# A change to a kernel

A Trainium2 kernel in raw Bass. Each change is traced through the code before it is run; then its result is given, and at the end why.

## The inputs

From the reference program:

~~~python
D_MODEL = 1024
BATCH = 1
SEQ = 2048
DEPTH = 1
DEC_BATCH = 8
DEC_SEQ = 8
PAST_LEN = 1024
PAGE_SIZE = 128
DILATED_GROUPS = ((128, 1), (512, 4), (2048, 16))
N_GROUPS = 3
HEADS_PER_GROUP = 4
HEAD_DIM_A = 64
N_HEADS_A = N_GROUPS * HEADS_PER_GROUP
WIDTH_A = N_HEADS_A * HEAD_DIM_A
STEPS_BACK = 128
A_BLOCK = 128
N_HEADS_B = 6
HEAD_DIM_B = 128
WIDTH_B = N_HEADS_B * HEAD_DIM_B
CONV_WIDTH = 4
CONV_DIM = 3 * WIDTH_B
GDN_CHUNK = 64
COL_QA = 0
COL_KA = COL_QA + WIDTH_A
COL_VA = COL_KA + WIDTH_A
COL_ZA = COL_VA + WIDTH_A
COL_QKVB = COL_ZA + WIDTH_A
COL_ZB = COL_QKVB + CONV_DIM
COL_AB = COL_ZB + WIDTH_B
COL_BB = COL_AB + N_HEADS_B
COL_GA = COL_BB + N_HEADS_B
COL_GB = COL_GA + D_MODEL
IN_WIDTH = COL_GB + D_MODEL
DEEPNORM_ALPHA = (2 * DEPTH) ** 0.25
DEEPNORM_BETA = (8 * DEPTH) ** -0.25
LN_EPS = 1e-5
RMS_EPS = 1e-6
kernel_name = 'dilated_swa_gated_deltanet_hybrid_step'
_drawn_inputs = setup_inputs
def setup_inputs(seed: int = 0) -> dict:
    key = jax.random.key(seed)
    ks = jax.random.split(key, 21)
    f32 = jnp.float32
    nrm = lambda k, shape, s: jax.random.normal(k, shape, f32) * s
    win_len = [min(w, PAST_LEN) for (w, _) in DILATED_GROUPS]
    win_shape = lambda L: (DEPTH, DEC_BATCH, L, 2, HEADS_PER_GROUP, HEAD_DIM_A)
    dt = jnp.exp(jax.random.uniform(ks[14], (DEPTH, N_HEADS_B), f32, np.log(1e-3), np.log(1e-1)))
    return {
        'x_prompt': nrm(ks[0], (BATCH, SEQ, D_MODEL), 1.0),
        'x_sample': nrm(ks[1], (DEC_BATCH, DEC_SEQ, D_MODEL), 1.0),
        'c_prompt': nrm(ks[2], (BATCH, D_MODEL), 1.0),
        'c_sample': nrm(ks[3], (DEC_BATCH, D_MODEL), 1.0),
        'cache_win1': nrm(ks[4], win_shape(win_len[0]), 1.0),
        'cache_win2': nrm(ks[5], win_shape(win_len[1]), 1.0),
        'cache_win3': nrm(ks[6], win_shape(win_len[2]), 1.0),
        'state_gdn': nrm(ks[7], (DEPTH, DEC_BATCH, N_HEADS_B, HEAD_DIM_B, HEAD_DIM_B), 0.2),
        'state_conv': nrm(ks[8], (DEPTH, DEC_BATCH, CONV_WIDTH - 1, CONV_DIM), 1.0),
        'w_ada': nrm(ks[9], (DEPTH, D_MODEL, 3 * D_MODEL), 0.5 * D_MODEL ** -0.5),
        'b_ada': nrm(ks[10], (DEPTH, 3 * D_MODEL), 0.01),
        'w_in': nrm(ks[11], (DEPTH, D_MODEL, IN_WIDTH), D_MODEL ** -0.5),
        'conv_w': nrm(ks[12], (DEPTH, CONV_WIDTH, CONV_DIM), CONV_WIDTH ** -0.5),
        'a_log': jnp.log(jax.random.uniform(ks[13], (DEPTH, N_HEADS_B), f32, 1.0, 16.0)),
        'dt_bias': dt + jnp.log(-jnp.expm1(-dt)),
        'gdn_norm': 1.0 + nrm(ks[15], (DEPTH, HEAD_DIM_B), 0.02),
        'w_out_a': nrm(ks[16], (DEPTH, WIDTH_A, D_MODEL), WIDTH_A ** -0.5),
        'w_out_b': nrm(ks[17], (DEPTH, WIDTH_B, D_MODEL), WIDTH_B ** -0.5),
        'w_o': nrm(ks[18], (DEPTH, D_MODEL, D_MODEL), DEEPNORM_BETA * D_MODEL ** -0.5),
        'ln_g': 1.0 + nrm(ks[19], (DEPTH, D_MODEL), 0.02),
        'ln_b': nrm(ks[20], (DEPTH, D_MODEL), 0.02),
    }
def setup_inputs(seed=0):
    import zlib
    import numpy as np
    out = dict(_drawn_inputs(seed))
    spreads = {}
    factors = {'cache_win1': 8.0,
     'cache_win2': 8.0,
     'cache_win3': 8.0,
     'gdn_norm': 8.0,
     'w_out_a': 4.192,
     'ln_g': 2.839,
     'ln_b': 2.949}
    for name, (base, spread) in spreads.items():
        noise = np.random.default_rng([zlib.crc32(name.encode()), seed]).standard_normal(out[name].shape)
        drawn = base * np.exp(spread * noise) if base else spread * noise
        out[name] = __import__('jax').numpy.asarray(drawn.astype(out[name].dtype))
    for name, factor in factors.items():
        out[name] = (out[name] * factor).astype(out[name].dtype)
    return out
~~~

## The kernel

This version passes the check below. Parts that the changes do not touch are left out, as marked.

~~~python
from contextlib import ExitStack
import numpy as np
import concourse.bass as bass
from concourse import mybir
F32 = mybir.dt.float32
F32R = mybir.dt.float32r
ALU = mybir.AluOpType
ACT = mybir.ActivationFunctionType
AX = mybir.AxisListType
P = 128
D = 1024
KT = D // P
SEQ = 2048
NSEQ, TS = 8, 8
SAMP = NSEQ * TS
# ... lines 16 to 18 left out
NG = len(GROUPS)
HPG, DH = 4, 64
GW = HPG * DH
WA = NG * GW
NHB, DB = 6, 128
# ... lines 24 to 32 left out
NBLK = SEQ // P
# ... lines 34 to 39 left out
EXT = TAPS - 1 + TS
# ... lines 41 to 54 left out
SS = SAMP // 2
HS = NSEQ // 2
# ... lines 57 to 69 left out
S_PRE, S_SAMP = TAPS - 1, TAPS - 1 + PT
S_W = S_SAMP + NSEQ * EXT
def modulate_and_project(nc, t, sc, ab, g_last, head):
    with ExitStack() as ctx:
        sb = lambda name, shape, dt=F32, where=ctx: where.enter_context(nc.sbuf_tensor(name, shape, dt))
        sem = t["sem"]
# ... lines 76 to 112 left out
        c_sb, b_ss, ident = sb("ada_c", [P, KT, NC]), sb("ada_b_ss", [P, 2 * KT]), sb("ada_ident", [P, P])
        mods = sb("ada_mods", [P, 2 * KT, NC])
        bank = [ctx.enter_context(nc.psum_tensor(f"ps_f{b}", [P, 512], F32)) for b in range(8)]
        SETS, D_BANK, N_BANK = (bank[0:3], bank[3:6]), bank[6], bank[7]
# ... lines 117 to 119 left out
        cleared, silu_done, ada_done, row_put, turned, mod_ready = (sem(n) for n in ("ada_cleared", "silu_done", "ada_done", "ada_row_put", "ada_turned", "mod_ready"))
        of = lambda name, keys: {k: sem(f"{name}_{k[0]}_{k[1]}") for k in keys}
        READ = [(s, m) for s in range(2) for m in ("11", "12", "21", "22")] + [(0, "21v")]
# ... lines 123 to 515 left out
        def _(dve):
# ... lines 517 to 521 left out
            def weigh(q, name):
                b11, b21, b12, b22 = sources(q)
                dve.wait_ge(raw_in[q % 2], 16 * (q // 2 + 1))
                if name == "T1":
                    dve.wait_ge(w_lo_done[0], q + 1)
                    put(dve.tensor_tensor(b11, b12, b11, ALU.subtract), T1)
                elif name == "T3":
                    dve.wait_ge(T1, q + 1)
                    put(dve.tensor_tensor(b12, b22, b12, ALU.subtract), T3)
                elif name == "T2":
                    dve.wait_ge(T1, q + 1)
                    if q:
                        dve.wait_ge(full[3], units(q - 1))
                    if q == NPAIR:
                        wait_value(dve, len(VB) - 1)
                    put(dve.tensor_tensor(w_sum[:, :], b22, b11, ALU.subtract), T2)
                else:
                    dve.wait_ge(w_lo_done[1], q + 1)
                    dve.wait_ge(T2, q + 1)
                    put(dve.tensor_tensor(b21, b21, w_sum[:, :], ALU.subtract), N4)
# ... lines 542 to 580 left out
            def add(q, u, h, j):
# ... lines 582 to 600 left out
                if m < n:
                    left, right = left[:, m:n], right[:, m:n]
                    if is_conv(q):
                        dst = x[:, S_SAMP:S_W].rearrange("p (s e) -> p s e", e=EXT)[:, HS * h:HS * (h + 1), S_PRE:]
                        left, right = (y.rearrange("p (s e) -> p s e", e=TS) for y in (left, right))
                    else:
                        dst = x[:, S_SAMP + SS * h:S_SAMP + SS * (h + 1)]
# ... lines 608 to 780 left out
        def _(pool):
# ... lines 782 to 787 left out
            def store(q):
                s, n = of_pass(q), SPAN[of_pass(q)]
                dst = t[dict(q="q_d", k="k_T", z="z_d", g="g_d")[kind(q)]]
# ... lines 791 to 835 left out
PAIR = 2 * DH
NP_ = HPG // 2
NPT = NG * NP_
MASKED = -1.0e30
HEAD = 4 * P
def first_pair(nc, t, scope):
    sb = lambda name, shape, where=scope: where.enter_context(nc.sbuf_tensor(name, shape, F32))
    pair = dict(causal_T=sb("causal_T", [P, P]), sub_w=sb("sub_w0", [NSUB, SUB // 2, SUB]))
    with ExitStack() as early:
        pair.update(tri=sb("tri_incl", [P, 2, P], early), same=sb("same", [P, 2, P], early), norm_rows=sb("norm_in", [NHB * NBLK, 2, P], early))
# ... lines 846 to 852 stand in the diff
def system_blocks(t, c, UA, s):
    rows = lambda a: slice(SUB * a, SUB * (a + 1))
# ... lines 855 to 860 left out
def eliminate(dve, u, w, prod, step, p, i):
    n, m, done = i // 2 + 1, PIVOTS - i, SUB_STEPS * p + steps_before(i)
    sets = [slice(s, n, 2) for s in range(min(n, 2))]
    for s, rows in enumerate(sets):
# ... lines 865 to 867 left out
        dve.tensor_tensor(prod[:, rows, 0:m], u[:, i:i + 1, i + 1:].broadcast_to(some), w[:, rows, i:i + 1].broadcast_to(some), ALU.mult).then_inc(step, 1)
# ... lines 869 to 871 left out
def head_places(nc, coef_shape):
# ... lines 873 to 877 left out
        head.update(bias=sb("bias_p", [P, NG, HPG, 2 * P]), ident=sb("ident_a", [P, P]))
    head.update(qk_in=nc.alloc_semaphore(name="head_qk_in"), v_in=nc.alloc_semaphore(name="head_v_in"),
# ... lines 880 to 887 left out
def sample_inputs(nc, t, scope, pair, first):
    sb = lambda where, name, shape: where.enter_context(nc.sbuf_tensor(name, shape, F32))
    with ExitStack() as early:
        pair.update(UA=sb(early, "UA_first", [P, 2, NHB, 2, P]), G_in=sb(early, "G_first", [P, 2, NHB, P]),
                    ET=sb(early, "ET_first", [P, 2, NHB, P]), xkq=sb(early, "xkq_first", [P, 4, NHB, 2, P]),
                    xv=sb(early, "xv_first", [P, 2, NHB, P]))
    late = dict(kc=sb(scope, "kc", [P, NSEQ, NP_, CACHED]), q_in=sb(scope, "q_s", [P, NPT, SAMP]),
                k_new=sb(scope, "k_new", [P, NPT, SAMP]), v_new=sb(scope, "v_new", [SAMP, NG, GW]),
                bias=sb(scope, "bias_s", [P, 2, KEYS]), ident=sb(scope, "ident_s", [P, P]),
                q_bd=sb(scope, "q_bd_s", [P, NPT, NSEQ, HPG, TS]))
    late.update(dt_b=sb(scope, "dt_b", [P, NHB]), a_log=sb(scope, "a_log", [P, NHB]))
    words = lambda x: int(np.prod(x.shape[1:]))
    sb(scope, "first_rest", [P, sum(words(first[name]) for name in ('q', 'k', 'v')) - sum(map(words, late.values()))])
    sem = t["sem"]
    late.update(k_in=[sem(f"kc_in{a}") for a in range(2)], small_in=sem("small_in_s"), put=sem("q_put_s"))
    return late
def attend_prompt(nc, t, first, late, pair, g_last):
    with ExitStack() as ctx:
        sb = lambda name, shape, dt=F32: ctx.enter_context(nc.sbuf_tensor(name, shape, dt))
        pb = lambda name, shape: ctx.enter_context(nc.psum_tensor(name, shape, F32))
        sem = t["sem"]
# ... lines 909 to 914 left out
        bias, ident = first["bias"], first["ident"]
# ... lines 916 to 918 left out
        probs_T = sb("probs_T", [P, NP_, 4, P])
# ... lines 920 to 923 left out
        ps_t = [pb(f"ps_t{p}", [P, 4, P]) for p in range(NP_)]
        ps_o = pb("ps_o", [P, NP_, P])
# ... lines 926 to 934 left out
        t_full = [sem(f"t_full{p}") for p in range(NP_)]
        t_read = [sem(f"t_read{p}") for p in range(NP_)]
        row_stored = [sem(f"row_stored{g}") for g in range(NG)]
        stats_stored = sem("stats_stored")
        late.update(rows_out=row_stored, stats_out=stats_stored)
# ... lines 940 to 1041 left out
        def _(pool):
# ... lines 1043 to 1046 left out
            for p in range(NP_):
                for h in range(2):
                    half = slice(DH * h, DH * (h + 1))
# ... lines 1050 to 1054 left out
        def _(pe):
            pe.wait_ge(first_in[0], 32)
            def score(x):
                for p in range(NP_):
                    if x.after(1):
                        pe.wait_ge(s_read[p], 2 * x.u)
                    for h in range(2):
                        half = slice(DH * h, DH * (h + 1))
# ... lines 1063 to 1076 left out
            def weigh(x):
                if x.after(1):
                    pe.wait_ge(o_read, x.u)
                for p in range(NP_):
                    pe.wait_ge(t_read[p], x.u + 1)
                    for b in range(x.kb):
                        for h in range(2):
                            v = v_sb[x.g][:, x.b - (x.kb - 1) + b, DH * (2 * p + h):DH * (2 * p + h + 1)]
                            last = pe.matmul(ps_o[DH * h:DH * (h + 1), p, :], v, probs_T[:, p, 2 * h + b, :],
                                             start=b == 0, stop=b == x.kb - 1, tile_position=(0, DH * h))
                last.then_inc(o_full, 1)
# ... lines 1088 to 1106 left out
        def turn(eng, copy, p, x):
# ... lines 1108 to 1110 left out
            src, dst = ps_t[p][:, :, :], probs_T[:, p, :, :]
            if x.kb == 1:
                src, dst = ps_t[p][:, 0:4:2, :], probs_T[:, p, 0:4:2, :]
            copy(dst, src).then_inc(t_read[p], 1)
        @block.vector
        def _(dve):
            dve.wait_ge(g_last, 32)
            dve.wait_ge(bias0_in, 16)
            def maxima(x):
                for p in range(NP_):
                    dve.wait_ge(s_full[p], x.u + 1)
                    if x.after(2):
                        dve.wait_ge(exp_done[p], 2 * (x.u - 1))
                    if x.after(1):
                        dve.wait_ge(stat_put, x.u)
                    dve.memset(turnstile[:, p:p + 1], 0.0)
                    for h in range(2):
                        head = 2 * p + h
                        off = 2 * P - P * x.kb
                        dve.tensor_tensor_reduce(out=scores[:, x.slot, p, h, 0:P * x.kb], in0=ps_s[p][h][:, 0:P * x.kb],
                                                 in1=bias[:, x.g, head, off:], scale=DH ** -0.5, scalar=-3.0e38, op0=ALU.add,
                                                 op1=ALU.max, accum_out=top[:, head:head + 1]).then_inc(s_read[p], 1)
                for p in range(NP_):
                    dve.wait_ge(s_read[p], 2 * (x.u + 1))
                dve.tensor_scalar(neg[:, x.slot, :], top[:, :], -1.0, None, ALU.mult).then_inc(neg_put, 1)
                dve.tensor_scalar(stats[:, x.g, x.b:x.b + 1, 0:HPG], top[:, :].unsqueeze(1), -1.0, None,
                                  ALU.mult).then_inc(stat_put, 1)
# ... lines 1138 to 1155 left out
        def _(act):
            def exps(x):
                act.wait_ge(neg_put, x.u + 1)
                for p in range(NP_):
                    if x.after(2):
                        act.wait_ge(t_full[p], x.u - 1)
                    for h in range(2):
                        head = 2 * p + h
                        act.activation(probs[:, x.slot, p, h, 0:P * x.kb], scores[:, x.slot, p, h, 0:P * x.kb], ACT.Exp,
                                       bias=neg[:, x.slot, head:head + 1],
                                       accum_out=stats[:, x.g, x.b:x.b + 1, HPG + head]).then_inc(exp_done[p], 1)
            def step(nxt, now, prev):
                if prev:
                    turn(act, lambda o, i: act.activation(o, i, ACT.Copy), 1, prev)
# ... lines 1170 to 1173 left out
KT_C = CACHED // P
HALF = NSEQ // 2
QR = HPG * TS
NEWC = NG * SAMP
BANKS = [P + NEWC, KEPT[1]] + [512] * (KEPT[2] // 512)
# ... lines 1179 to 1184 stand in the diff
        sb = lambda name, shape, dt=F32: ctx.enter_context(nc.sbuf_tensor(name, shape, dt))
        pb = lambda name, shape: ctx.enter_context(nc.psum_tensor(name, shape, F32))
        sem = t["sem"]
        kc, k_new, v_new, bias, ident, q_bd = (late[n] for n in ("kc", "k_new", "v_new", "bias", "ident", "q_bd"))
        k_in, small_in, q_put = late["k_in"], late["small_in"], late["put"]
        vc = sb("vc", [P, NSEQ, KT_C, GW])
        probs = sb("probs_s", [P, KEYS])
        probs_T = sb("probs_T_s", [P, KT_C, P])
        new_T = sb("new_T_s", [SAMP, NG, P])
# ... lines 1194 to 1197 left out
        att = sb("att_s", [P, NPT, SAMP])
        o_rows = sb("o_rows_s", [P, WA])
        dt_b, a_log, tri, same, rows = late["dt_b"], late["a_log"], pair["tri"], pair["same"], pair["norm_rows"]
# ... lines 1201 to 1204 left out
        UA, G_in, ET, xkq = (pair[n] for n in ("UA", "G_in", "ET", "xkq"))
        gram, masked, G_used, E_done, u_out = (pair[n] for n in ("gram", "masked", "G_used", "E_done", "u_out"))
        g_c = sb("g_c", [P, NBLK, NHB])
        ps_s = [pb(f"ps_ss{b}", [P, 512]) for b in range(len(BANKS))]
        ps_t = [pb(f"ps_st{b}", [P, 4, P]) for b in range(2)]
        ps_o = pb("ps_so", [P, 2 * 512])
        ps_g = pb("ps_G", [P, 512])
# ... lines 1212 to 1218 stand in the diff
        row_put, row_out = sem("g_row_put"), sem("g_row_out")
        W = NHB * NBLK
        AT_SS = 2 * NB * NHB
# ... lines 1222 to 1227 stand in the diff
        over = lambda s: s.unsqueeze(1).broadcast_to([P, NB, NHB])
        block = ctx.enter_context(nc.Block(name="attend_samples"))
        ROUNDS = [list(range(r, min(r + 4, KT_C))) for r in range(0, KT_C, 4)] + ["new"]
# ... lines 1231 to 1234 left out
        def _(sp):
# ... lines 1236 to 1240 left out
            sp.wait_ge(scored, 1)
            load_kq(0), load_kq(1)
            for c in range(2):
                sp.wait_ge(masked, 3 * c + 3)
                for dst, src in system_blocks(t, c, UA[:, c], 0):
                    sp.dma_start(dst, src).then_inc(u_out[0], 16)
            for s in range(2):
                sp.wait_ge(u_out[s], 64)
            sp.dma_start(pair["sub_u"][0:NSUB // 2], system_of(t, 0)).then_inc(pair["sub_in"][0], 16)
            sp.wait_ge(scored, 2)
# ... lines 1251 to 1262 stand in the diff
            pool.wait_ge(late["stats_out"], 16 * 6)
            for g in range(NG):
                pool.wait_ge(late["rows_out"][g], 16 * 4)
            for s in range(HALF):
# ... lines 1267 to 1276 stand in the diff
                pool.wait_ge(masked, 3 * c + 3)
                for dst, src in system_blocks(t, c, UA[:, c], 1):
                    pool.dma_start(dst, src).then_inc(u_out[1], 16)
            for s in range(2):
                pool.wait_ge(u_out[s], 64)
            pool.dma_start(pair["sub_u"][NSUB // 2:], system_of(t, 0)).then_inc(pair["sub_in"][1], 16)
        @block.tensor
        def _(pe):
            pe.wait_ge(q_put, 1 + 4 * NG)
            def score(a):
                pe.wait_ge(k_in[a], 16 * HALF)
# ... lines 1288 to 1301 left out
                last.then_inc(scored, 1)
            def turn(a):
                pe.wait_ge(softened, a + 1)
                if a:
                    pe.wait_ge(att_put, 4)
                for r, tiles in enumerate(ROUNDS):
                    u = len(ROUNDS) * a + r
                    if u >= 2:
# ... lines 1310 to 1315 stand in the diff
                    else:
# ... lines 1317 to 1323 stand in the diff
                    pe.wait_ge(o_put, 1)
                for g in range(NG):
                    cols = slice(GW * g, GW * (g + 1))
                    pe.matmul(ps_o[:, cols], new_T[:, g, :], v_new[:, g, :], start=True, stop=False)
                    for k in range(tile0[g], tile0[g + 1]):
# ... lines 1329 to 1336 stand in the diff
                for p in range(NP_):
                    for g in range(NG):
                        at = GW * g + PAIR * p
                        last = pe.transpose(ps_t[p][:, g, :], o_rows[:, at:at + PAIR], ident[:, :])
                last.then_inc(o_turned, 1)
            def turn_norms():
                pe.wait_ge(norm_in, 16 * NHB)
                for z in range(2):
                    last = pe.transpose(ss[:, z].rearrange("p f b -> p (f b)"), rows[:, z, :], ident[0:W, 0:W])
                last.then_inc(turned_norms, 1)
            def add_up():
                pe.wait_ge(loaded, 64)
                pe.wait_ge(v, 5)
                for n, m in enumerate((tri, same)):
                    pe.matmul(sums(n, *prompt).rearrange("p (b h) -> p b h", h=NHB), m[:, 0, :], c["g"][:, 0:NBLK], start=True, stop=True)
# ... lines 1352 to 1357 stand in the diff
                    if c:
                        pe.wait_ge(masked, u + 1)
                    else:
                        pe.wait_ge(maxed, 2)
                    for h in (2 * u, 2 * u + 1):
                        last = pe.matmul(ps_s[u][:, 256 * (h % 2):256 * (h % 2 + 1)], xkq[:, c, h, 0, :],
                                         xkq[:, c, h, :, :].rearrange("p a n -> p (a n)"), start=True, stop=True)
                    last.then_inc(gram, 1)
            score(0)
            add_up()
            turn_norms()
# ... lines 1369 to 1376 stand in the diff
            turn_back(1)
        @block.vector
        def _(dve):
            n = [0]
            def link(ins):
                n[0] += 1
                ins.then_inc(chain, 1)
                dve.wait_ge(chain, n[0])
            def maxima(a):
                dve.wait_ge(small_in, 80)
                dve.wait_ge(scored, a + 1)
                if a:
                    dve.wait_ge(t_full, len(ROUNDS))
                at = 0
                for b, w in enumerate(BANKS):
                    ins = dve.tensor_tensor_reduce(out=probs[:, at:at + w], in0=ps_s[b][:, 0:w], in1=bias[:, a, at:at + w],
                                                   scale=1.0, scalar=-3.0e38, op0=ALU.add, op1=ALU.max,
                                                   accum_out=top[:, b:b + 1])
                    at += w
                    if b < len(BANKS) - 1:
                        link(ins)
                ins.then_inc(maxed, 1)
                dve.wait_ge(maxed, a + 1)
                dve.tensor_reduce(neg[:, :], top[:, :], AX.X, ALU.max, negate=True).then_inc(neg_done, 1)
            def shares(a):
# ... lines 1402 to 1431 stand in the diff
                ins.then_inc(v, 1)
                dve.wait_ge(v, l[0])
            def polished(ins):
                m[0] += 1
                ins.then_inc(polish, 1)
# ... lines 1437 to 1443 left out
            def steps_of_g():
# ... lines 1445 to 1449 left out
                dve.tensor_copy(g_c[:, :, :], c["g"][:, 0:NBLK]).then_inc(g_flat, 1)
# ... lines 1451 to 1463 left out
            def sums_of_g():
# ... lines 1465 to 1467 left out
                for rows_, bl in (prompt, sample):
# ... lines 1469 to 1471 left out
                    if bl.start == 0:
                        dve.tensor_tensor(c["log_c_G"][:, bl], log_c[:, 0].rearrange("p h b -> p b h"), G, ALU.subtract)
# ... lines 1474 to 1476 left out
            def products():
                dve.wait_ge(a_done, 8)
# ... lines 1479 to 1488 stand in the diff
                    dve.wait_ge(gram, 3 * c + u + 1)
                    two = slice(2 * u, 2 * u + 2)
                    dve.tensor_tensor(UA[:, c, two], ps_s[u][:, :].rearrange("p (h a n) -> p h a n", h=2, a=2),
                                      ET[:, c, two].unsqueeze(2).broadcast_to([P, 2, 2, P]), ALU.mult).then_inc(masked, 1)
            def solve(piece):
                if piece == 0:
                    for s in range(2):
                        dve.wait_ge(pair["sub_in"][s], 16)
                    dve.wait_ge(pair["sub_ready"], 16)
                for i in range(4 * piece, 4 * piece + 4):
                    eliminate(dve, pair["sub_u"], pair["sub_w"], sub_prod, pair["sub_step"], 0, i)
# ... lines 1500 to 1502 left out
            maxima(0)
            rows_of_G()
# ... lines 1505 to 1520 stand in the diff
            def link(ins):
                n[0] += 1
                ins.then_inc(a_done, 1)
                act.wait_ge(a_done, n[0])
            def exps(a):
# ... lines 1526 to 1528 left out
                act.activation(probs[:, :], probs[:, :], ACT.Exp, bias=neg[:, :], accum_out=den[:, :]).then_inc(exped, 1)
# ... lines 1530 to 1539 left out
            act.activation(rn[:, :], rn[:, :], ACT.Exp, scale=-0.5).then_inc(rough, 1)
# ... lines 1541 to 1544 left out
            act.activation(log_c[:, 1], log_c[:, 0], ACT.Exp, scale=-1.0).then_inc(logged, 1)
            act.wait_ge(v, 11)
            link(act.activation(c["eG"][:, 0:NBLK], c["G"][:, 0:NBLK], ACT.Exp))
            link(act.activation(c["eG"][0:SAMP, NBLK:], c["G"][0:SAMP, NBLK:], ACT.Exp))
            two = coef[:, 0:NBLK, 3:5, :].rearrange("p b c h -> p b (c h)")
            link(act.activation(two, two, ACT.Exp))
            two = coef[0:SAMP, NBLK:, 3:5, :].rearrange("p b c h -> p b (c h)")
            link(act.activation(two, two, ACT.Exp))
# ... lines 1553 to 1563 stand in the diff
class Steps:
    def __init__(self, sem, names):
        self.sem, self.names, self.n = sem, names, 0
    def done(self, ins, name):
        assert self.names[self.n % len(self.names)] == name, (name, self.names[self.n % len(self.names)])
        self.n += 1
        ins.then_inc(self.sem, 1)
    def wait(self, eng, name, i=0):
        eng.wait_ge(self.sem, len(self.names) * i + self.names.index(name) + 1)
    def wait_back(self, eng, name, i):
        if not (isinstance(i, int) and i < 2):
            eng.wait_ge(self.sem, len(self.names) * i + self.names.index(name) + 1 - 2 * len(self.names))
    def wait_last(self, eng, name, i):
        if not (isinstance(i, int) and i == 0):
            eng.wait_ge(self.sem, len(self.names) * i + self.names.index(name) + 1 - len(self.names))
# ... lines 1579 to 1608 left out
    late.update(loaded=t["sem"]("e_loaded"), st_in=t["sem"]("e_state_in"), gate_in=t["sem"]("gate_in"))
# ... lines 1610 to 1640 left out
def delta_prompt(nc, t, coef, late, pair, sc, tail):
    NP2 = NBLK // 2
    with ExitStack() as ctx:
        sb = lambda name, shape, dt=F32: ctx.enter_context(nc.sbuf_tensor(name, shape, dt))
        sem = t["sem"]
# ... lines 1646 to 1648 left out
        ident, causal_T = pair["ident"], pair["causal_T"]
        xkq = [pair["xkq"][:, j] for j in range(4)] + many("xkq", 4, [P, NHB, 2, P])
        xv = [pair["xv"][:, j] for j in range(2)] + many("xv", 2, HW)
        G_in, ET = ([pair[n][:, j] for j in range(2)] for n in ("G_in", "ET"))
        UA = [pair["UA"][:, j] for j in range(2)] + many("UA", 4, [P, NHB, 2, P])
        k_dec, bv = many("k_dec", 4, HW), many("bv", 4, HW)
        TT = many("TT", 2, [P, 2, NHB, P])
# ... lines 1656 to 1658 left out
        S, S_dec, rv, vn, qs, o = sb("S", HW), sb("S_dec", HW), sb("rv", HW), sb("vn", HW), sb("qs", HW), many("o_d", 2, HW)
# ... lines 1660 to 1667 left out
        u_out, sub_in = pair["u_out"], [[pair["sub_in"][s], sem(f"sub_in{s}1")] for s in range(2)]
        sub_out, tt_in = sem("sub_out"), [[sem(f"tt_in{s}{j}") for j in range(2)] for s in range(2)]
        o_out, o_last, s_out = [sem(f"o_out{j}") for j in range(2)], sem("o_last"), sem("s_out")
        late.update(o_out=o_out, o_last=o_last, s_out=s_out)
        G_loaded, sub_ready = pair["G_loaded"], [pair["sub_ready"], sem("sub_ready1")]
        G_used = pair["G_used"]
# ... lines 1674 to 1678 left out
        rv_put, S_put, o_put, faded = sem("rv_put"), sem("S_put"), sem("o_put"), sem("S_faded")
        E_done, kd_put, bv_put, TT32, TT64 = pair["E_done"], sem("kd_put"), sem("bv_put"), sem("TT32"), sem("TT64")
# ... lines 1681 to 1690 left out
        def load_solution(q, p, s):
# ... lines 1692 to 1696 left out
            for a in range(P // SUB):
                dst = TT[p % 2].rearrange("p c h r -> p (c h) r")
# ... lines 1699 to 1796 left out
        def _(pool):
# ... lines 1798 to 1801 left out
            def gates(c):
                pool.wait_ge(G_loaded[c % 2], 16 * (c // 2))
                if c >= 2:
                    pool.wait_ge(masked, 3 * (c - 2) + 3)
                pool.tensor_tensor(ET[c % 2][:, :, :], G_in[c % 2][:, :, :], heads2(causal_T), ALU.add).then_inc(G_used, 1)
# ... lines 1807 to 1842 left out
        def _(pe):
            pe.wait_ge(pair["causal_in"], 32)
            def grams(c, parts=range(3)):
                x = xkq[c % 8]
                if 0 in parts:
                    pe.wait_ge(xkq_in[c % 8], 32 * (c // 8 + 1))
                for u in parts:
                    if c % 2 and u:
                        pe.wait_ge(masked, 3 * (c - 1) + u)
                    elif c >= 2:
                        pe.wait_ge(kd_put if bank_of(c, u) < 2 else bv_put, c - c % 2 - 1)
                    for h in (2 * u, 2 * u + 1):
                        last = pe.matmul(A[bank_of(c, u)][:, 256 * (h % 2):256 * (h % 2 + 1)], x[:, h, 0, :],
                                         x[:, h, :, :].rearrange("p a n -> p (a n)"), start=True, stop=True)
                    last.then_inc(gram, 1)
# ... lines 1858 to 1951 left out
            def outputs(c):
                for z in range(2):
                    pe.wait_ge(vn_put, 2 * c + z + 1)
                    for h in range(3 * z, 3 * z + 3):
                        last = pe.matmul(C[z][:, h % 3, :], k_dec[c % 4][:, h, :], vn[:, h, :], start=True, stop=True)
                    last.then_inc(kv, 1)
                for z in range(2):
                    pe.wait_ge(qs_put, 2 * c + z + 1)
                    for h in range(3 * z, 3 * z + 3):
                        last = pe.matmul(C[2 + z][:, h % 3, :], UA[c % 6][:, h, 1, :], vn[:, h, :], start=True, stop=True)
                    last.then_inc(Av, 1)
            def gates():
                pe.wait_ge(gate_in, 16 * 7)
                pe.wait_ge(kd_put, NBLK - 1)
                for z in range(2):
                    for k in range(KT + 1):
                        for s in range(4):
                            at = slice(P * s, P * (s + 1))
                            lhs, rhs = (sc[:, k, :], w_gate[k][:, 512 * z:512 * (z + 1)]) if k < KT else (late["ones"][0:1, 0:SUB], b_gate[z])
                            last = pe.matmul(A[z][SUB * s:SUB * (s + 1), 0:P], lhs, rhs[:, at], start=k == 0, stop=k == KT,
                                             tile_position=(0, SUB * s))
                last.then_inc(gate_full, 1)
# ... lines 1974 to 2023 left out
        def _(dve):
            def mask(c):
                dve.wait_ge(E_done, c + 1)
                if c >= 6:
                    dve.wait_ge(Av, 2 * (c - 6) + 2)
                    for s in range(2):
                        dve.wait_ge(u_out[s], 32 * (c - 5))
                for u in range(3):
                    dve.wait_ge(gram, 3 * c + u + 1)
                    two = slice(2 * u, 2 * u + 2)
                    dve.tensor_tensor(UA[c % 6][:, two, :, :], A[bank_of(c, u)].rearrange("p (h a n) -> p h a n", h=2, a=2),
                                      ET[c % 2][:, two, :].unsqueeze(2).broadcast_to([P, 2, 2, P]), ALU.mult).then_inc(masked, 1)
            def solve(p, piece):
                u, w = sub_u[p % 2], sub_w[p % 2]
                if piece == 0:
                    for s in range(2):
                        dve.wait_ge(sub_in[s][p % 2], 16 * (p // 2 + 1))
                    dve.wait_ge(sub_ready[p % 2], 16 * (p // 2 + 1))
                for i in range(4 * piece, min(4 * piece + 4, PIVOTS)):
                    eliminate(dve, u, w, sub_prod, sub_step, p, i)
# ... lines 2044 to 2051 left out
                    last = dve.transpose(T[c % 2][r, :, col:col + SUB], x[r, :, r])
                last.then_inc(Td, 1)
            def residual(c):
# ... lines 2055 to 2060 stand in the diff
                        last = dve.scalar_tensor_tensor(out=rv[:, h, :], in0=C[z][:, h % 3, :], scalar=cf("eG", c, h),
                                                        in1=bv[c % 4][:, h, :], op0=ALU.mult, op1=ALU.subtract)
# ... lines 2063 to 2069 left out
            def result(c):
                if c >= 2:
                    dve.wait_ge(o_out[c % 2], 16 * (c // 2))
                for z in range(2):
                    dve.wait_ge(Av, 2 * c + z + 1)
                    dve.tensor_tensor(o[c % 2][:, H3[z], :], C[2 + z][:, 0:3, :], qs[:, H3[z], :], ALU.add).then_inc(o_put, 1)
# ... lines 2076 to 2082 stand in the diff
                    state(c)
                if it == NP2 - 1:
                    first_differences(dve, tail, 1)
                if later(it + 1):
                    solve(it + 1, 5), solve(it + 1, 6), solve(it + 1, 7)
                if later(it + 2):
                    mask(a)
                if has(it):
                    result(c)
                if later(it + 2):
                    mask(a + 1)
# ... lines 2094 to 2111 left out
        def _(act):
# ... lines 2113 to 2159 left out
            def put64(c):
                act.wait_ge(YT64, c + 1)
                act.activation(TT[c // 2 % 2][0:64, c % 2, :, 64:], A[2 * (c % 2) + 1][0:64, 0:384].rearrange("p (h n) -> p h n", n=64),
                               ACT.Copy, scale=-1.0).then_inc(TT64, 1)
            def queries(c):
                for z in range(2):
                    act.wait_ge(qS, 2 * c + z + 1)
                    if c:
                        act.wait_ge(o_put, 2 * (c - 1) + z + 1)
                    for h in range(3 * z, 3 * z + 3):
                        last = act.activation(qs[:, h, :], C[2 + z][:, h % 3, :], ACT.Copy, scale=cf("eG", c, h))
                    last.then_inc(qs_put, 1)
            def fade(c):
                if c == 0:
                    act.wait_ge(zeroed, 2)
                for z in range(2):
                    if c:
                        act.wait_ge(S_put, 2 * (c - 1) + z + 1)
                    for h in range(3 * z, 3 * z + 3):
                        last = act.activation(S_dec[:, h, :], S[:, h, :], ACT.Copy, scale=cf("decay_S", c, h))
                    last.then_inc(faded, 1)
# ... lines 2181 to 2186 stand in the diff
            for it in ITS:
                a, b, c = 2 * (it + 2), 2 * (it + 1), 2 * it
# ... lines 2189 to 2239 left out
def heads2(x):
    return x[:, :].unsqueeze(1).broadcast_to([P, NHB, P])
def delta_samples(nc, t, coef, late, eps_o, tail, s_kept):
    with ExitStack() as ctx:
        sb = lambda name, shape, dt=F32: ctx.enter_context(nc.sbuf_tensor(name, shape, dt))
        pb = lambda name, shape: ctx.enter_context(nc.psum_tensor(name, shape, F32))
        sem = t["sem"]
        R = SAMP
        ident, ones, tri, limit, level0, level0_T, levels, of_seq, in_seq, x, st, loaded = (
            late[n] for n in ("ident", "ones", "tri", "limit", "level0", "level0_T", "levels", "of_seq", "in_seq", "x", "st", "loaded"))
        AT, T, TT = sb("AT_e", [R, NHB, R]), sb("T_e", [R, NHB, R]), sb("TT_e", [R, NHB, R])
# ... lines 2251 to 2266 left out
        bank = [pb(f"ps_e{b}", [P, 512]) for b in range(8)]
# ... lines 2268 to 2289 left out
        pair = lambda z, h: bank[z][R * (h % 2):R * (h % 2 + 1), P * (h // 2):P * (h // 2 + 1)]
# ... lines 2291 to 2451 left out
        def _(dve):
# ... lines 2453 to 2531 left out
            def gated_part(b, k):
# ... lines 2533 to 2535 left out
                for lo, hi in [(4 * k, 4 * k + 4)] if k != 1 else [(4, 6), (6, 8)]:
                    src = of_bank(b, k)[:, lo - 4 * k:hi - 4 * k, :]
                    if hi <= KA:
                        ins = tt(gated_of[b][:, lo:hi, :], src, rows2[:, b, lo:hi, :], ALU.mult)
# ... lines 2540 to 2603 left out
SUP = 256
NSUP = SEQ // SUP
KA = WA // P
FEW = T_ZA + T_ZB
RAW = 2
RING_M = 4
RING_G = 3
NF = D // P
LASTW = SUP + SAMP
# ... lines 2613 to 2616 left out
def first_blocks(nc, t, coef_shape):
    with ExitStack() as early:
# ... lines 2619 to 2621 left out
        first.update(ident=sb("ident_f", [P, P]))
        with ExitStack() as place:
            first["state"] = place.enter_context(nc.sbuf_tensor("state_new0", [P, NSEQ, P], F32))
        first.update(prod=sb("prod", [P, 2, LASTW]), merged=sb("merged", [P, 2, LASTW]),
                     stat=sb("stat_f", [P, 2, NG, NSTAT]), norm=sb("norm_f", [P, 1]))
# ... lines 2627 to 2629 left out
        with ExitStack() as rows:
            first["rows"] = rows.enter_context(nc.sbuf_tensor("rows_f", [P, 2, 2 * KA, P], F32))
        first.update(x=sb("x_res", [P, 2, D]), gate_p=sb("gate_p", [P, D]))
        first.update(z=sb("z_f", [P, FEW, P]), w_raw=sb("w_tail_first", [P, 2 * KA * P]))
# ... lines 2634 to 2642 left out
        first.update(gated=sb("gated_f", [P, FEW, P]), z_one=sb("z_one_f", [P, FEW, P]), gated_one=sb("gated_one_f", [P, FEW, P]))
    sem = t["sem"]
    cut = lambda at, n: [first["small"][:, j, at:at + n] for j in range(2)]
    first.update(least=cut(0, HPG), total=cut(HPG, HPG))
# ... lines 2647 to 2650 left out
    first.update(const_in=sem("tail_in"), w_first_in=sem("tail_w_in"), w_hi_put=sem("tail_w_hi"),
                 row_in=[sem(f"tail_rows{b}") for b in range(2)], z_in=[sem(f"tail_z{b}") for b in range(2)],
                 dve=[Steps(sem(f"tail_dve{b}"), ["least", "diff", "wd", "total", "rtotal", "share", "ss", "eps", "rs", "o", "att", "g0", "g1", "g2"]) for b in range(2)],
                 act=[Steps(sem(f"tail_act{b}"), three + ["root", "hi"]) for b, three in enumerate((["share", "squares", "spread"], ["share", "spread", "squares"]))],
                 pe=[Steps(sem(f"tail_pe{b}"), ["turn0", "turn1", "turn2"]) for b in range(2)])
    first["words"] = -(-int(np.prod(coef_shape[1:])) // 8) * 8 + P + SUB * SUB + SUB // 2 * SUB + (4 * KA + FEW + 2 * KA) * P
    return first
def merge_and_finish(nc, t, eps_o, first, s_kept):
    with ExitStack() as ctx:
# ... lines 2660 to 2662 left out
        sem = t["sem"]
        sb("first_blocks", [P, first["words"]])
        ident, norm, prod, merged, rows2, stat2 = (first[n] for n in ("ident", "norm", "prod", "merged", "rows", "stat"))
# ... lines 2666 to 2670 left out
        gates = sb("gates", [P, RING_G, 2, LASTW])
# ... lines 2672 to 2688 left out
        ps_m = [ctx.enter_context(nc.psum_tensor(f"ps_fm{b}", [P, 512], F32)) for b in range(RING_M)]
        with ExitStack() as early:
            ps_t = [early.enter_context(nc.psum_tensor(f"ps_ft{b}", [P, 4, P], F32)) for b in range(3)]
        ps_o = [ctx.enter_context(nc.psum_tensor(f"ps_out{j}", [P, 2, 512], F32)) for j in range(2)]
# ... lines 2693 to 2713 left out
        LAST = NSUP - 1
# ... lines 2715 to 3114 left out
    tiles = lambda m: m.reshape(KT, P, -1, P).transpose(2, 1, 0, 3).reshape(-1, P, KT * P)
# ... lines 3116 to 3133 left out
    bias = np.full((P, NG, HPG, 2 * P), MASKED, f)
# ... lines 3135 to 3143 left out
        new = tok[:, None] - tok[None, :]
# ... lines 3145 to 3154 left out
    pair = lambda b: ((i // (2 * b) == j // (2 * b)) & (i // b % 2 == 1) & (j // b % 2 == 0)).astype(f)
    low = lambda m, b: m.reshape(P, -1, 2, b)[:, :, 0, :].reshape(P, P // 2)
    tri = (i <= j).astype(f)
# ... lines 3158 to 3177 left out
        def sem(name):
            taken.append(nc.alloc_semaphore(name=name))
            return taken[-1]
# ... lines 3181 to 3198 left out
            coef = inner.enter_context(nc.sbuf_tensor("coef", [P, NBLK + 1, len(COEF), NHB], F32))
# ... lines 3200 to 3203 left out
                pair["ident"] = early.enter_context(nc.sbuf_tensor("ident_top", [P, P], F32))
# ... lines 3205 to 3253 left out
~~~

## The check

Each version is built for the chip and then run in the instruction-level simulator with its race detector on. The run must end, and the outputs must be finite and agree with the reference within bounds. A version can fail by a data race, a semaphore race, a deadlock, NaN or inf, wrong values, a read of memory that it has not written, or a refusal by the build. The simulator fills memory that was never written with NaN and refuses most reads of bytes that still belong to an earlier tile.

## Change 1, to the kernel above

~~~diff
--- before.py
+++ after.py
@@ -846,7 +846,7 @@
     pair["sub_u"] = sb("sub_u0", [NSUB, SUB, SUB])
     sem = t["sem"]
     pair.update(xkq_in=[sem(f"xkq_in{j}") for j in range(4)], xv_in=[sem(f"xv_in{j}") for j in range(2)], loaded=sem("g_loaded"),
-                norm_in=sem("g_norm_in"), u_out=[sem(f"u_out{s}") for s in range(2)], sub_in=[sem(f"sub_in{s}0") for s in range(2)], G_first_in=sem("G_first_in"),
+                norm_in=sem("g_norm_in"), u_out=[sem(f"u_out{s}") for s in range(2)], sub_in=[sem(f"sub_in{s}0") for s in range(2)], att_out=sem("att_out"),
                 G_loaded=[sem(f"G_loaded{j}") for j in range(2)], sub_ready=sem("sub_ready0"), G_used=sem("G_used"), gram=sem("gram"),
                 masked=sem("UA_done"), sub_step=sem("sub_step"), E_done=sem("E_done"), causal_in=sem("causal_in"))
     return pair
@@ -1179,6 +1179,7 @@
 KEYS = sum(BANKS)
 COEF = ("beta", "neg_beta_eG", "eG", "decay_k", "decay_S", "G", "g", "c", "decay_kc", "norm_k", "log_c_G")
 LEAST_C = 1.0e-30
+BEFORE = 6
 def attend_samples(nc, t, late, ab, coef, eps_o, pair):
     NB = NBLK + 1
     with ExitStack() as ctx:
@@ -1212,7 +1213,7 @@
         v_in = [sem(f"vc_in{a}") for a in range(2)]
         scored, attended, maxed, softened = sem("scored"), sem("attended"), sem("maxed"), sem("softened")
         chain, neg_done, o_put, o_turned = sem("chain_s"), sem("neg_done_s"), sem("o_put_s"), sem("o_turned_s")
-        exped, t_full, t_read, att_put, att_out = sem("exped"), sem("t_full_s"), sem("t_read_s"), sem("att_put"), sem("att_out")
+        exped, t_full, t_read, att_put = sem("exped"), sem("t_full_s"), sem("t_read_s"), sem("att_put")
         loaded, v, a_done, summed = pair["loaded"], sem("g_dve"), sem("g_act"), sem("g_summed")
         rough, polish, cleared, logged = sem("g_rough"), sem("g_polish"), sem("g_cleared"), sem("g_logged")
         norm_in, turned_norms, g_flat = pair["norm_in"], sem("g_turned"), sem("g_flat")
@@ -1222,6 +1223,7 @@
         ss = ps_g[:, AT_SS:AT_SS + 2 * W].rearrange("p (z f b) -> p z f b", z=2, b=NBLK)
         sums = lambda n, rows_, bl: ps_g[rows_, NB * NHB * n + NHB * bl.start:NB * NHB * n + NHB * bl.stop]
         flat_G = ps_t[1][0:W, 0, :]
+        place_of_G = lambda c, h: ps_t[0][:, h - 2, :] if c and h >= 2 else ps_o[:, P * (NHB * c + h):P * (NHB * c + h + 1)]
         prompt, sample = (slice(0, P), slice(0, NBLK)), (slice(0, SAMP), slice(NBLK, NB))
         c = {n: coef[:, :, k, :] for k, n in enumerate(COEF)}
         whole = {n: c[n][:, 0:NBLK].rearrange("p b h -> p h b") for n in COEF}
@@ -1251,12 +1253,11 @@
             load_kq(2), load_kq(3)
             for c in range(2):
                 sp.dma_start(pair["xv"][:, c], features[:, 2 * NHB:3 * NHB, P * c:P * (c + 1)]).then_inc(pair["xv_in"][c], 16)
-            sp.wait_ge(G_used, 2)
+            sp.wait_ge(row_out, 16)
             for c in range(2, 4):
                 sp.dma_start(G_in[:, c % 2].rearrange("p h n -> p (h n)"), t["G_rows"][c].partition_broadcast(P)).then_inc(pair["G_loaded"][c % 2], 16)
             sp.wait_ge(att_put, 8)
-            sp.dma_start(t["att_s"], att[:, :, :]).then_inc(att_out, 16)
-            sp.wait_ge(att_out, 16)
+            sp.dma_start(t["att_s"], att[:, :, :]).then_inc(pair["att_out"], 16)
         @block.gpsimd
         def _(pool):
             pool.memset(coef[:, :, :, :], 0.0).then_inc(cleared, 1)
@@ -1267,10 +1268,6 @@
                 pool.dma_start(vc[:, s], t["v_cache"][s]).then_inc(v_in[0], 16)
             pool.wait_ge(row_put, 1)
             pool.dma_start(t["G_rows"].rearrange("b (h p) -> (b h) p", p=P), G_row[:, :]).then_inc(row_out, 16)
-            pool.wait_ge(row_out, 16)
-            pool.wait_ge(scored, 1)
-            for c in range(2):
-                pool.dma_start(G_in[:, c].rearrange("p h n -> p (h n)"), t["G_rows"][c].partition_broadcast(P)).then_inc(pair["G_first_in"], 16)
             for s in range(HALF, NSEQ):
                 pool.dma_start(vc[:, s], t["v_cache"][s]).then_inc(v_in[1], 16)
             for c in range(2):
@@ -1310,6 +1307,8 @@
                         pe.wait_ge(t_read, u - 1)
                     elif u == 1:
                         pe.wait_ge(row_put, 1)
+                    if u == 2:
+                        decay_sums(0)
                     if tiles == "new":
                         for g in range(NG):
                             last = pe.transpose(ps_t[u % 2][0:SAMP, g, :], probs[:, P + SAMP * g:P + SAMP * (g + 1)], ident[:, :])
@@ -1317,7 +1316,7 @@
                         for n, k in enumerate(tiles):
                             last = pe.transpose(ps_t[u % 2][:, n, :], probs[:, col[k]:col[k] + P], ident[:, :])
                     last.then_inc(t_full, 1)
-            def weigh(a, after_two=lambda: None):
+            def weigh(a):
                 pe.wait_ge(v_in[a], 16 * HALF)
                 pe.wait_ge(t_read, len(ROUNDS) * (a + 1))
                 if a:
@@ -1329,8 +1328,6 @@
                         for s in range(HALF):
                             last = pe.matmul(ps_o[strip(s), cols], probs_T[:, k, strip(s)], vc[:, HALF * a + s, k, :],
                                              start=False, stop=k == tile0[g + 1] - 1, tile_position=(0, QR * s))
-                    if g == 1:
-                        after_two()
                 last.then_inc(attended, 1)
             def turn_back(a):
                 pe.wait_ge(o_put, a + 1)
@@ -1352,6 +1349,13 @@
                     pe.matmul(sums(n, *sample).unsqueeze(1), m[0:SAMP, 1, 0:SAMP], c["g"][0:SAMP, NBLK:], start=True, stop=True)
                 pe.wait_ge(g_flat, 1)
                 pe.matmul(flat_G, g_c[:, :, :].rearrange("p b h -> p (b h)"), tri[:, 0, :], start=True, stop=True).then_inc(summed, 1)
+            def decay_sums(c):
+                if c == 0:
+                    pe.wait_ge(pair["causal_in"], 32)
+                for h in range(NHB):
+                    pe.matmul(place_of_G(c, h), g_c[:, c, h:h + 1].broadcast_to([P, P]), tri[:, 0, :], start=True, stop=False)
+                    last = pe.matmul(place_of_G(c, h), ident[:, :], pair["causal_T"][:, :], start=False, stop=True)
+                last.then_inc(G_used, 1)
             def grams(c):
                 pe.wait_ge(pair["xkq_in"][c], 32)
                 for u in range(3):
@@ -1369,8 +1373,11 @@
             pe.wait_ge(maxed, 1)
             score(1)
             turn(0)
-            grams(0)
-            weigh(0, lambda: grams(1))
+            pe.wait_ge(t_read, len(ROUNDS) - 1)
+            decay_sums(1)
+            grams(0), grams(1)
+            pe.wait_ge(E_done, 2)
+            weigh(0)
             turn_back(0)
             turn(1)
             weigh(1)
@@ -1402,30 +1409,15 @@
                 dve.wait_ge(exped, a + 1)
                 link(dve.reciprocal(rden[:, :], den[:, :]))
                 dve.tensor_scalar(probs[:, :], probs[:, :], rden[:, :], None, ALU.mult).then_inc(softened, 1)
-            def turned(a):
+            def turned():
                 for r, tiles in enumerate(ROUNDS):
-                    dve.wait_ge(t_full, len(ROUNDS) * a + r + 1)
-                    if a and r == 0:
-                        dve.wait_ge(attended, 1)
-                    src = ps_t[(len(ROUNDS) * a + r) % 2]
+                    dve.wait_ge(t_full, r + 1)
+                    src = ps_t[r % 2]
                     if tiles == "new":
                         ins = dve.tensor_copy(new_T[:, :, :], src[0:SAMP, 0:NG, :])
                     else:
                         ins = dve.tensor_copy(probs_T[:, tiles[0]:tiles[-1] + 1, :], src[:, 0:len(tiles), :])
                     ins.then_inc(t_read, 1)
-            def outputs(a):
-                dve.wait_ge(attended, a + 1)
-                if a:
-                    dve.wait_ge(o_turned, 1)
-                dve.tensor_copy(o_rows[:, 0:2 * GW], ps_o[:, 0:2 * GW])
-                dve.tensor_copy(o_rows[:, 2 * GW:], ps_o[:, 2 * GW:NG * GW]).then_inc(o_put, 1)
-                dve.wait_ge(o_turned, a + 1)
-                for p in range(NP_):
-                    for h in range(2):
-                        half = slice(DH * h, DH * (h + 1))
-                        dst = att[half, :, SAMP // 2 * a:SAMP // 2 * (a + 1)].rearrange("p (g q) (s e) -> p g q s e", q=NP_, e=TS)
-                        src = ps_t[p][half, 0:NG, :].rearrange("p g (s h e) -> p g s h e", s=HALF, e=TS)
-                        dve.tensor_copy(dst[:, :, p], src[:, :, :, 2 * p + h, :]).then_inc(att_put, 1)
             m, l = [0], [0]
             def decay(ins):
                 l[0] += 1
@@ -1479,10 +1471,6 @@
                 dve.tensor_tensor(c["decay_kc"], c["decay_k"], c["c"], ALU.mult).then_inc(v, 1)
                 dve.scalar_tensor_tensor(out=c["neg_beta_eG"], in0=c["eG"], scalar=-1.0, in1=c["beta"],
                                          op0=ALU.mult, op1=ALU.mult).then_inc(v, 1)
-            def gates(c):
-                dve.wait_ge(pair["causal_in"], 32)
-                dve.wait_ge(pair["G_first_in"], 32)
-                dve.tensor_tensor(ET[:, c], G_in[:, c], heads2(pair["causal_T"]), ALU.add).then_inc(G_used, 1)
             def mask(c):
                 dve.wait_ge(E_done, c + 1)
                 for u in range(3):
@@ -1505,16 +1493,14 @@
             norms()
             shares(0)
             sums_of_g()
-            turned(0)
-            gates(0), gates(1)
-            maxima(1), shares(1)
-            mask(0), mask(1)
-            outputs(0)
-            turned(1)
+            turned()
+            maxima(1)
+            mask(0)
+            shares(1)
+            mask(1)
             products()
-            solve(0), solve(1), solve(2)
-            outputs(1)
-            solve(3), solve(4)
+            for piece in range(BEFORE):
+                solve(piece)
         @block.scalar
         def _(act):
             n = [0]
@@ -1553,11 +1539,35 @@
             def decays(c):
                 act.wait_ge(G_used, c + 1)
                 for h in range(NHB):
-                    last = act.activation(ET[:, c, h, :], ET[:, c, h, :], ACT.Exp, bias=coef[:, c, COEF.index("log_c_G"), h:h + 1])
+                    last = act.activation(ET[:, c, h, :], place_of_G(c, h), ACT.Exp, bias=coef[:, c, COEF.index("log_c_G"), h:h + 1])
                 last.then_inc(E_done, 1)
+            def turned():
+                for r, tiles in enumerate(ROUNDS):
+                    u = len(ROUNDS) + r
+                    act.wait_ge(t_full, u + 1)
+                    src = ps_t[u % 2]
+                    if tiles == "new":
+                        ins = act.activation(new_T[:, :, :], src[0:SAMP, 0:NG, :], ACT.Copy)
+                    else:
+                        ins = act.activation(probs_T[:, tiles[0]:tiles[-1] + 1, :], src[:, 0:len(tiles), :], ACT.Copy)
+                    ins.then_inc(t_read, 1)
+            def outputs(a):
+                act.wait_ge(attended, a + 1)
+                act.activation(o_rows[:, 0:2 * GW], ps_o[:, 0:2 * GW], ACT.Copy)
+                act.activation(o_rows[:, 2 * GW:], ps_o[:, 2 * GW:NG * GW], ACT.Copy).then_inc(o_put, 1)
+                act.wait_ge(o_turned, a + 1)
+                for p in range(NP_):
+                    for h in range(2):
+                        half = slice(DH * h, DH * (h + 1))
+                        dst = att[half, :, SAMP // 2 * a:SAMP // 2 * (a + 1)].rearrange("p (g q) (s e) -> p g q s e", q=NP_, e=TS)
+                        src = ps_t[p][half, 0:NG, :].rearrange("p g (s h e) -> p g s h e", s=HALF, e=TS)
+                        act.activation(dst[:, :, p], src[:, :, :, 2 * p + h, :], ACT.Copy).then_inc(att_put, 1)
             decays(0)
             exps(1)
             decays(1)
+            outputs(0)
+            turned()
+            outputs(1)
 NCO = len(COEF)
 LEVELS = [2 ** n for n in range(1, 7)]
 BIG = 1.0e30
@@ -2055,6 +2065,8 @@
                 for z in range(2):
                     dve.wait_ge(kS, 2 * c + z + 1)
                     dve.wait_ge(bv_put, c + 1)
+                    if c == 0:
+                        dve.wait_ge(pair["att_out"], 16)
                     if c:
                         dve.wait_ge(Tr, 2 * (c - 1) + z + 1)
                     for h in range(3 * z, 3 * z + 3):
@@ -2076,7 +2088,8 @@
             for it in ITS:
                 a, b, c = 2 * (it + 2), 2 * (it + 1), 2 * it
                 if it == -1:
-                    solve(0, 5), solve(0, 6), solve(0, 7)
+                    for piece in range(BEFORE, 8):
+                        solve(0, piece)
                 if later(it + 1):
                     solve(it + 1, 3), solve(it + 1, 4)
                 if has(it):
@@ -2181,6 +2194,8 @@
             def new_values(c):
                 for z in range(2):
                     act.wait_ge(Tr, 2 * c + z + 1)
+                    if c == 0:
+                        act.wait_ge(pair["att_out"], 16)
                     if c:
                         act.wait_ge(Av, 2 * (c - 1) + z + 1)
                     act.activation(vn[:, H3[z], :], C[z][:, 0:3, :], ACT.Copy, scale=-1.0).then_inc(vn_put, 1)
~~~

### Trace

1. The hunks in order.
- first_pair: semaphore `G_first_in` goes and `att_out` enters `pair`. `BEFORE = 6` is new.
- attend_samples: the local `att_out` is dropped and `place_of_G` maps (c, h) to `ps_o` or `ps_t[0]`.
- sync: `G_used` 2 becomes `row_out` 16, and the end wait on `att_out` goes.
- gpsimd: two waits and the two first `G_in` loads go.
- tensor: `decay_sums(0)` enters `turn` at u == 2. `decay_sums(1)`, `grams(0)`, `grams(1)` and a wait on `E_done` 2 stand before `weigh(0)`.
- vector: `gates`, `outputs` and the second `turned` go, the masks are reordered, and six solve pieces run.
- scalar: `decays` reads `place_of_G`; `turned` and `outputs` arrive.
- delta_prompt: waits on `att_out` before the first `rv` and `vn` writes; solve pieces 6 and 7 remain.

2. Sizes. P + NEWC = 128 + 192 = 320. Eight banks total: `ps_t` takes 2, `ps_o` 2 and `ps_g` 1, so at most 3 remain for `BANKS`, which has at least 3 if KEPT[2] >= 512. With KEPT[1] = KEPT[2] = 512, CACHED is 1152 and `KT_C` 9, so `ROUNDS` is [0..3], [4..7], [8], "new": four rounds.

3. Do the decay values stay the same? `g_c[:, c, h:h+1].broadcast_to([P, P])` as stationary with `tri[:, 0, :]` gives sum over p of g[p] tri[p, n] in every row, which is G[n] on all partitions. That matches the broadcast row formed from `flat_G`. The identity matmul adds `causal_T`; if its mask is the finite `MASKED`, zero times it is finite. The mask constant is in left-out lines. Each pair uses start then stop on 128 columns, one bank each. The values agree.

4. Who writes the operands? `g_c` was waited for by `g_flat` in `add_up`, `tri` by `loaded` 64, and `causal_T` by `causal_in` 32 at c == 0. `ident` serves the transposes of `turn` already. `tri` lies where `sub_u0` is allocated later, but the load of `sub_u` follows `u_out` 64, then `masked` 6, then `E_done` 2, then `G_used` 2, which PE raises after its last read of `tri`. Ordered.

5. `log_c_G` used to be covered by `G_used` from DVE. Now `decays(0)` relies on `act.wait_ge(v, 11)`. `add_up` uses v = 5, and ACT reads the sample G after 11, so 11 lies in the second trip of the loop, past the prompt trip's `log_c_G`. Closed.

6. `ET`, `UA` and `G_in` alias the start of `kc`. Words: UA 0-3072, G_in to 4608, ET to 6144, while kc's first half is 9216. ACT writes ET after `G_used` 1, raised by PE after `score(0)` in its own order. SP loads G_in after `scored` 2. The `row_out` 16 wait covers the DRAM write of `G_rows` before SP reads it. Removing the first loads leaves no reader of G_in blocks 0 and 1 in this block.

7. Deadlock walk. PE turn(0): u=0; u=1 after `row_put`; u=2 after `t_read` 1, then decay_sums(0); u=3 after `t_read` 2. Then `t_read` 3, decay_sums(1), and grams(0) after `maxed` 2. DVE: turned gives `t_read` 4, maxima(1) needs `t_full` 4, and mask(0) needs `E_done` 1 and `gram` 1..3. grams(1) needs `masked` 1..3. shares(1) needs `exped` 2, which ACT gives after decays(0). decays(1) needs `G_used` 2. Then weigh(0), outputs(0), turn_back(0), `att_put` 4, turn(1), and ACT turned. No cycle.

8. Is `t_read` met by two engines' increments? DVE makes 1-4; weigh(0) waits for 4 before `attended`, and ACT increments only after `attended` 1. Values 5-8 are ACT's alone. The removed `attended` 1 and `o_turned` 1 waits on DVE are replaced by ACT's own in outputs(0). No mixed count.

9. Are the ACT operands legal? The new copies read PSUM fp32 and write SBUF with at most three free dims. `ET[:, c, h, :]` is 128 wide. These are allowed.

10. Banks of `place_of_G`. c=0: `ps_o` columns 0-767, so h = 0..3 in its first bank and h = 4, 5 (512-767) in its second. c=1: h = 0, 1 at columns 768-1023, also the second bank, and h = 2..5 in `ps_t[0]`. `ps_t[0]` is free: `t_read` 3 says round 2 was copied. What frees the second bank of `ps_o`? decays(0) on ACT reads columns 512-767 there and raises `E_done` to 1 on its last activation. PE, between `G_used` = 1 and decay_sums(1), waits for `t_read` 2 and 3 only, both from DVE's `turned`, which waits only on `t_full`. `E_done` is first waited for by PE as `pe.wait_ge(E_done, 2)`, after decay_sums(1).

11. Can they meet in time? After `G_used` 1 ACT runs six activations of 128 columns with a pointer bias, roughly 0.3 us each, so h = 4, 5 fall at about 1.2 to 1.8 us. PE in that span does one transpose, waits for DVE's 512-column copy, does three transposes, waits for a 128-column copy, then writes columns 768-1023 by fp32 matmuls. That lands near 1 us onward. No bytes are shared, yet the bank and all four quadrants are. The PSUM page of the Trainium skill says a TensorE write against a ScalarE read in one bank and quadrant collides even at disjoint columns, and that synchronisation must go by bank. ACT may also be late with exps of coefficients, widening the window. Nothing closes this.

12. Other bank pairs. decays(1) reads `ps_t[0]` and `ps_o`, while PE writes only `ps_s` until `E_done` 2. DVE's round 3 copy reads `ps_t[1]`. Grams reuse `ps_s` after `maxed` 2 or `masked`. Clean.

13. `att` outlives the block: SP no longer waits for `att_out`. rv and vn wait for 16 before their first writes. Whether another buffer overlays `att` depends on left-out allocations, so that cannot be settled here. Solve pieces 0-5 and 6, 7 cover the same pivots once.

14. Weighing. Values, counts and waits hold. The open fault is PE's decay_sums(1) writing the second `ps_o` bank while ACT's decays(0) may still read it. The forecast is a PSUM bank conflict, with a pass left if the detector compares bytes alone or the timing misses.

Verdict before the run: it fails with a data race (chance of passing: 39 in 100).

### Result

The version failed with a data race.

~~~text
PsumBankConflict: PSUM bank conflict (core 0): PE WRITE(ps_so) and the earlier Activation READ(ps_so) both use PSUM bank 6, partitions 0-31, and nothing orders them: the earlier instruction is Activation instruction #1238 and engine PE is only synchronized with Activation instructions through #1228.
Prior Instruction I-21268 : ACT Activation out=[dt.float32@ET_first_set+640:[[1536, 128], [1, 128]]] in=[dt.float32@ps_so_set+640:[[1024, 128], [1, 128]], dt.float32@coef_set+65:[[1122, 128], [1, 1]], 1, 0] func=ActivationFunctionType.Exp  update:S[E_done]++1
Current Instruction I-20790 :  PE Matmult wait:S[t_read_s]>=3 out=[dt.float32@ps_so_set+768:[[1024, 128], [1, 128]]] in=[dt.float32@tri_incl_set:[[256, 128], [1, 128]], dt.float32@g_c_set+6:[[96, 128], [0, 128]]] start_tensor_calc=True stop_tensor_calc=False tile_size=(128, 128) tile_position=(0, 0) 
~~~

## Trying a fix

Steps 10 and 11 found this. The message's PE write at `ps_so` +768 is `place_of_G(1, 0)`; the earlier ACT read at +640, into `ET_first` +640, is `decays(0)` for h = 5. PE waited only for `t_read_s` >= 3. It needs `E_done` 1 before `decay_sums(1)`.

~~~diff
--- before.py
+++ after.py
@@ -1375,4 +1375,5 @@
             turn(0)
             pe.wait_ge(t_read, len(ROUNDS) - 1)
+            pe.wait_ge(E_done, 1)
             decay_sums(1)
             grams(0), grams(1)
~~~

`E_done` 1 is raised by the last activation of `decays(0)`, so all its reads of `ps_o` precede the new writes. That activation needs only `G_used` 1 and `v` 11, both raised without `decay_sums(1)`, so no cycle is expected. `E_done` 2 follows `G_used` 2 and cannot race with the wait. The remaining risk is a second fault: the left-out layout under `att`, or the mask value passing through the identity matmul. Chance of passing: 80 in 100.

The patched version passed the check.

The pass confirms that the added wait orders the two accesses and closes no cycle; no chip ran it. It cures the fault. It gives up the overlap of `decays(0)` with all of `decay_sums(1)`, though of the second call just h=0 and 1 write a bank that `decays(0)` reads. Two uses of "only" in the text of the try are false: `pe.wait_ge(maxed, 1)` also precedes the write, and `act.wait_ge(a_done, n[0])` among others precedes `decays(0)`.

## Why change 1 failed

The rule, from the PSUM page of the Trainium skill and the checker's message, is per bank and quadrant: a TensorE write overlapping a ScalarE read there raises `PSUM_COLLISION` and can corrupt the read, disjoint bytes or not. Before the change `decays` read `ET` in SBUF, and `ps_o` was read by DVE's `outputs`, which `o_put` held apart from PE's next write. A chip run would be harmed whenever the two overlap; not run.

The trace in hindsight. The forecast was right, and steps 10 and 11 decided it: the bank is shared and `E_done` is awaited too late.

Step 2 guessed `KT_C` 9 and four rounds from left-out constants; the message's 3 for `len(ROUNDS) - 1` settles the four rounds. Step 5's place for `log_c_G` rests on left-out lines. Step 11's times are estimates and were not needed, since the checker asks for an ordering; they bear only on the chip.

Step 13's doubt about what overlays `att` is not settled by the failure. The patched version keeps the same `att_out` waits and passed, so the check found no fault there.

To carry over. When matmul outputs move into slices of a PSUM tensor that another engine reads, divide the fp32 columns, counted from the start of a bank, by 512. Wherever a TensorE write and another engine's read or write share a bank and a 32-partition quadrant, require that waits order the two, directly or through other engines, even where the columns are disjoint.
